# A change to a kernel

A Trainium2 kernel in raw Bass. Each change is traced through the code before it is run; then its result is given, and at the end why.

## The inputs

From the reference program:

~~~python
D_MODEL = 1024
BATCH = 1
SEQ = 1024
DEPTH = 1
DEC_BATCH = 8
DEC_SEQ = 1
PAST_LEN = 8192
PAGE_SIZE = 128
D_ATTN = D_MODEL // 2
D_CONV = D_MODEL // 2
N_HEADS = 8
HEAD_DIM = D_ATTN // N_HEADS
N_KV_HEADS = N_HEADS
N_IDX_HEADS = 8
IDX_DIM = 64
TOPK_MAX = 256
CONV_W = 31
N_BUCKETS = 32
MAX_DISTANCE = 128
Q_BLOCK = 128
EPS = 1e-6
D_IN_PROJ = 2 * D_ATTN + 2 * N_KV_HEADS * HEAD_DIM + N_IDX_HEADS * IDX_DIM + IDX_DIM + N_IDX_HEADS + 3 * D_CONV
kernel_name = "hymba_dsa_conformer_decode_step"
_drawn_inputs = setup_inputs
def setup_inputs(seed: int = 0) -> dict:
    key = jax.random.key(seed)
    ks = jax.random.split(key, 20)
    n_pages = PAST_LEN // PAGE_SIZE
    n_phys = (DEC_BATCH * n_pages * 5) // 4
    nrm = jax.random.normal
    f32 = jnp.float32
    x_prompt = nrm(ks[0], (BATCH, SEQ, D_MODEL), f32)
    x_sample = nrm(ks[1], (DEC_BATCH, DEC_SEQ, D_MODEL), f32)
    cache_k = nrm(ks[2], (DEPTH, n_phys, PAGE_SIZE, N_KV_HEADS, HEAD_DIM), f32)
    cache_v = nrm(ks[3], (DEPTH, n_phys, PAGE_SIZE, N_KV_HEADS, HEAD_DIM), f32)
    cache_k_idx = nrm(ks[4], (DEPTH, n_phys, PAGE_SIZE, IDX_DIM), f32)
    state_conv = 0.5 * nrm(ks[5], (DEPTH, DEC_BATCH, CONV_W - 1, D_CONV), f32)
    page_table = jax.random.permutation(ks[6], n_phys)[:DEC_BATCH * n_pages].reshape(DEC_BATCH, n_pages).astype(jnp.int32)
    rel_bias = 0.5 * nrm(ks[7], (N_BUCKETS, N_HEADS), f32)
    norm_g = 1.0 + 0.05 * nrm(ks[8], (DEPTH, D_MODEL), f32)
    w_in = nrm(ks[9], (DEPTH, D_MODEL, D_IN_PROJ), f32) * (D_MODEL ** -0.5)
    q_norm_g = 1.0 + 0.05 * nrm(ks[10], (DEPTH, HEAD_DIM), f32)
    k_norm_g = 1.0 + 0.05 * nrm(ks[11], (DEPTH, HEAD_DIM), f32)
    dw_w = nrm(ks[12], (DEPTH, CONV_W, D_CONV), f32) * (CONV_W ** -0.5)
    dw_b = 0.02 * nrm(ks[13], (DEPTH, D_CONV), f32)
    ln_g = 1.0 + 0.05 * nrm(ks[14], (DEPTH, D_CONV), f32)
    ln_b = 0.02 * nrm(ks[15], (DEPTH, D_CONV), f32)
    w_out = nrm(ks[16], (DEPTH, D_ATTN + D_CONV, D_MODEL), f32) * ((D_ATTN + D_CONV) ** -0.5)
    return {'x_prompt': x_prompt, 'x_sample': x_sample, 'cache_k': cache_k, 'cache_v': cache_v,
            'cache_k_idx': cache_k_idx, 'state_conv': state_conv, 'page_table': page_table,
            'rel_bias': rel_bias, 'norm_g': norm_g, 'w_in': w_in, 'q_norm_g': q_norm_g,
            'k_norm_g': k_norm_g, 'dw_w': dw_w, 'dw_b': dw_b, 'ln_g': ln_g, 'ln_b': ln_b,
            'w_out': w_out}
def setup_inputs(seed=0):
    import zlib
    import numpy as np
    out = dict(_drawn_inputs(seed))
    spreads = {}
    factors = {'rel_bias': 3.054, 'q_norm_g': 8.0, 'dw_b': 5.588, 'ln_g': 3.714, 'ln_b': 8.0}
    for name, (base, spread) in spreads.items():
        noise = np.random.default_rng([zlib.crc32(name.encode()), seed]).standard_normal(out[name].shape)
        drawn = base * np.exp(spread * noise) if base else spread * noise
        out[name] = jnp.asarray(drawn.astype(out[name].dtype))
    for name, factor in factors.items():
        out[name] = (out[name] * factor).astype(out[name].dtype)
    return out
~~~

## The kernel

This version passes the check below. Parts that the changes do not touch are left out, as marked.

~~~python
import concourse.bass as bass
from concourse import mybir
F32 = mybir.dt.float32
BF16 = mybir.dt.bfloat16
U16 = mybir.dt.uint16
U32 = mybir.dt.uint32
I32 = mybir.dt.int32
ALU = mybir.AluOpType
ACT = mybir.ActivationFunctionType
AXX = mybir.AxisListType.X
P = 128
D = 1024
KC = D // P
SEQ = 1024
NT = SEQ // P
# ... lines 16 to 26 left out
CW = 31
# ... lines 28 to 101 left out
        before = [(self.ds[u], self.n[u]) for u in self.units if self.n[u] and self.units[u] & self.units[unit]]
# ... lines 103 to 105 left out
    def full(self, tag):
        u, n = self.at[tag]
        return self.fs[u], n
# ... lines 109 to 115 left out
def build(nc, offs, x_prompt, x_sample, cache_k, cache_v, cache_ki, state_conv, page_table, rel_bias, norm_g,
# ... lines 117 to 168 left out
    gcT = sb("gcT", [P, 4, SEQ], F32, rGC)
# ... lines 170 to 175 left out
    conv = uT[:, :, CW - 1:CW - 1 + SEQ]
# ... lines 177 to 288 left out
    plan = PsumPlan(nc, units)
# ... lines 290 to 324 left out
    snew_ready = sem("snew_ready")
    drelu_done = sem("drelu_done")
    scd_out = [sem(f"scd_out{i}") for i in range(2)]
    sd_in = sem("sd_in")
    qz_ready = sem("qz_ready")
    relu_used = sem("relu_used")
    causal_done = sem("causal_done")
    masks_done = sem("masks_done")
    cand_ready = sem("cand_ready")
    act_counted = sem("act_counted")
    pool_step = sem("pool_step")
    ki_stored = sem("ki_stored")
    uzero_done = sem("uzero_done")
    last_rows_read = sem("last_rows_read")
    un_out = sem("un_out")
    u_done = sem("u_done")
    taps_done = sem("taps_done")
    chunk_out = sem("conv_chunk_out")
    chain_s = sem("dve_chain")
    zs_in = sem("zs_in")
    st_in = sem("st_in")
    d_step = {n: sem(f"d_{n}") for n in ("eqtot", "tot", "onehot", "idx", "isn", "bias", "u", "st", "cs", "ln", "lg", "negmax",
                                        "exp", "p", "mk", "rs", "mixa", "kuse")}
    kv_in = [sem(f"kv_in{i}") for i in range(3)]
    nmx_ready = sem("nmx_ready")
    exp_done = sem("exp_done")
    pv_done = sem("pv_done")
    at_ready = sem("at_ready")
    lnc = sem("ln_centered")
    lnq = sem("ln_squared")
    lnn = sem("ln_normed")
    lna = sem("ln_act")
    mixc_done = sem("mixc_done")
    x_again = [sem(f"x_again{i}") for i in range(2)]
    y_out = [sem(f"y_out{i}") for i in range(2)]
    NQ = [(g, t) for g in ("k", "q") for t in range(NT + 1)]
    SR = ["qi", "v", "ga"]
    TP3 = ROWS // 3
    PIECES = 12
    def piece_rows(m):
        a = m % 3 * TP3
        return a, min(TP3, SEQ - a)
    STEPS = [(i, h) for i in range(NT) for h in range(H)]
    IX = [(i, h) for i in range(2, NT) for h in range(H)]
# ... lines 369 to 379 stand in the diff
        return min(len(EV), (r + 1) * 9 // 10)
    def zn_stored(n):
        return 16 * sum(1 for j in range(n % 2, n + 1, 2) if NQ[j][0] == "k" or NQ[j][1] == NT)
    block = nc.Block()
    block.__enter__()
    @block.tensor
    def _(pe):
        seen = {}
        def wait(s, v):
            if seen.get(s.name, 0) < v:
                seen[s.name] = v
                pe.wait_ge(s, v)
        def begin(tag, unit):
            for s, v in plan.take(tag, unit):
                wait(s, v)
            return pt(tag)
        def mm(out, lhsT, rhs, start=True, stop=True):
            return nc.tensor.matmul(out, lhsT, rhs, start=start, stop=stop)
        def tr(out, in_, n=P):
            return nc.tensor.transpose(out, in_, ident[0:n, 0:n])
        wait(const_in, 16)
        for t in range(NT):
            wait(x_normed, t + 1)
            for half in range(2):
                o = begin(("xt", t, half), f"b{(2 * t + half) % 4}")
                for k in range(4):
                    last = tr(o[:, k * P:(k + 1) * P], xn[:, t, (4 * half + k) * P:(4 * half + k + 1) * P])
                last.then_inc(plan.fill_sem(("xt", t, half)), 1)
        wait(x_normed, NT + 1)
        o = begin(("xt", NT, 0), "b4")
        for k in range(KC):
            last = tr(o[:, k * NB:(k + 1) * NB], xs[:, k * P:(k + 1) * P], NB)
        last.then_inc(plan.fill_sem(("xt", NT, 0)), 1)
        wait(chan_in, 16 * 4)
        o = begin("chw", "b5")
        for c in range(4):
            last = tr(o[:, c * (CW + 3):(c + 1) * (CW + 3)], rows34[:, c * P:(c + 1) * P], CW + 3)
        last.then_inc(plan.fill_sem("chw"), 1)
        ring = [0]
        def natural(g, t):
            gi = ORDER.index(g)
            n = COLS[g][1]
            wait(w_in_sem[gi % 2], 16 * (gi // 2 + 1))
            for half in range(2 if t < NT else 1):
# ... lines 424 to 439 left out
        def back_to_rows(g):
# ... lines 441 to 443 left out
            for c in range(4):
                last = tr(o[0:NB, c * P:(c + 1) * P], sx[:, c, :])
            last.then_inc(plan.fill_sem(("z", g, NT)), 1)
        def ki_transpose(t):
            wait(*plan.drained(("z", "kw", t)))
            o = begin(("kt", t), f"b{4 + t % 2}")
            tr(o[:, 0:P], kiN[:, t, :, :].rearrange("p a d -> p (a d)")).then_inc(plan.fill_sem(("kt", t)), 1)
# ... lines 451 to 459 left out
        def last_rows(c):
            wait(u_done, 3 * c + 3)
            o = begin("cp", "b6") if c == 0 else pt("cp")
            last = tr(o[0:CW - 1, c * P:(c + 1) * P], uT[:, c, SEQ:SEQ + CW - 1])
# ... lines 464 to 470 left out
        for m in range(PIECES):
# ... lines 472 to 474 left out
            if m == 5:
                wait(d_step["u"], 1)
                o = begin("urow", "b7")
                for c in range(4):
                    last = tr(o[0:NB, c * P:(c + 1) * P], sT[:, 1, c, :])
# ... lines 480 to 538 left out
        for c in range(4):
            last = tr(o[:, c * NB:(c + 1) * NB], srow[:, c * P:(c + 1) * P], NB)
# ... lines 541 to 564 left out
        def norm_transpose(n):
            g, t = NQ[n]
            if t == NT:
                return
            wait(zn_ready, n + 1)
            o = begin(("tr", g, t), f"b{4 + n % 2}")
            for c in range(4):
                last = tr(o[:, c * P:(c + 1) * P], zN[:, n % 2, c * P:(c + 1) * P])
            last.then_inc(plan.fill_sem(("tr", g, t)), 1)
        def mean_of(tag, c_ap, n, unit, stat):
            o = begin((stat, tag), unit)
            for c in range(4):
                last = mm(o[:, 0:n], const("mean"), c_ap[:, c], c == 0, c == 3)
            last.then_inc(plan.fill_sem((stat, tag)), 1)
        def sl(half):
            return slice(half * 512, (half + 1) * 512)
        def row_variances(half):
            wait(lnq, half + 1)
            o = begin(("vc", half), f"b{6 + half}")
            for j in range(4):
                for c in range(4):
                    last = mm(o[:, j:j + 1], lnsq[:, c, j * P:(j + 1) * P], const("mean")[:, 0:1], c == 0, c == 3)
            last.then_inc(plan.fill_sem(("vc", half)), 1)
        def spread_rows(half):
            wait(d_step["rs"], 1)
            o = begin(("rs", half), f"b{6 + half}")
            for j in range(4):
                a = 4 * half + j
                last = mm(o[:, j * P:(j + 1) * P], rst[:, a:a + 1].broadcast_to([P, P]), ident)
            last.then_inc(plan.fill_sem(("rs", half)), 1)
        for n, (g, t) in enumerate(NQ):
            natural(g, t)
            if n == 2:
                equal_before()
            if n >= 3:
                norm_transpose(n - 3)
            if n == 3:
                chosen_before()
            if 5 <= n <= 8:
                for s in range(4 * (n - 5), 4 * (n - 4)):
                    rank_row(s)
            if 9 <= n <= 10:
                rank_pages(2 * (n - 9))
                rank_pages(2 * (n - 9) + 1)
            if n == 11:
# ... lines 610 to 618 stand in the diff
            norm_transpose(n)
        tcount = [0]
        def t_unit():
            tcount[0] += 1
            return f"b{4 + tcount[0] % 2}"
        def scores(n):
            i, h = STEPS[n]
            wait(qz_ready, len(IX) + n + 1)
            begin(("S", n), (("b0", "b2") if i < 4 else ("SA", "SB"))[n % 2])
            L = (i + 1) * P
            o = pair_of(("S", n), L)
            for a in range(0, L, 512):
                b = min(a + 512, L)
                last = mm(o[:, a:b], qz[:, h % 2, n // 2 % 2, :], kT[:, h // 2, a:b])
            last.then_inc(plan.fill_sem(("S", n)), 1)
        def probs_transpose(n):
            i, h = STEPS[n]
            wait(exp_done, n + 1)
            for grp in range(0, i + 1, 4):
                o = begin(("pt", n, grp), t_unit())
                for kb in range(grp, min(grp + 4, i + 1)):
                    last = tr(o[:, (kb - grp) * P:(kb - grp + 1) * P], Pm[n % 3][:, kb * P:(kb + 1) * P])
                last.then_inc(plan.fill_sem(("pt", n, grp)), 1)
        def values(n):
            i, h = STEPS[n]
            if h == 0:
                begin(("o", i), "b6")
            o = pt(("o", i))
            for grp in range(0, i + 1, 4):
                wait(*plan.drained(("pt", n, grp)))
            for kb in range(i + 1):
                last = mm(o[:, h * HD:(h + 1) * HD], PTs[:, n % 2, kb * P:(kb + 1) * P], V[:, kb, h * HD:(h + 1) * HD],
                          kb == 0, kb == i)
            if h == H - 1:
                last.then_inc(plan.fill_sem(("o", i)), 1)
            else:
                last.then_inc(pv_done, 1)
        def mix_transpose(i):
            wait(at_ready, i + 1)
            o = begin(("mt", i), t_unit())
            for c in range(4):
                last = tr(o[:, c * P:(c + 1) * P], attn[:, c * P:(c + 1) * P])
            last.then_inc(plan.fill_sem(("mt", i)), 1)
        def small_transposes(tag, src, sem_v, n_in, width):
            wait(*sem_v)
            o = begin(tag, "b7")
            for c in range(4):
                last = tr(o[:, c * width:(c + 1) * width], src[:, c * P:(c + 1) * P], n_in)
            last.then_inc(plan.fill_sem(tag), 1)
        def decode_piece(n):
# ... lines 669 to 688 left out
            if n == 34:
                wait(d_step["lg"], 1)
                o = begin("lt", "b7")
                for tl in range(2):
                    last = tr(o[0:64, tl * P:(tl + 1) * P], LG[:, tl].rearrange("p b h -> p (b h)"))
                last.then_inc(plan.fill_sem("lt"), 1)
            if n == 38:
                wait(d_step["p"], 1)
                o = begin("pT", "b7")
                for tl in range(2):
                    last = tr(o[:, tl * 64:(tl + 1) * 64], LT[:, tl * P:(tl + 1) * P], 64)
# ... lines 700 to 702 left out
                mm(o[0:NB, 0:8], const("s64t", 64), s64[:, 8:16]).then_inc(plan.fill_sem("pn"), 1)
            if 41 <= n < 49:
                b = n - 41
                wait(*plan.drained("pT"))
                o = begin(("pv", b), t_unit())
                for tl in range(2):
                    s = 16 + 2 * b + tl
                    wait(kv_in[s % 3], 16 * (s // 3 + 1))
                    last = mm(o[0:NB, :], Pn[:, tl, b * 8:b * 8 + 8], KVr[:, s % 3, :], tl == 0, tl == 1)
                last.then_inc(plan.fill_sem(("pv", b)), 1)
            if 42 <= n < 50:
                b = n - 42
                if b == 0:
                    begin("att", "b7")
                wait(d_step["mk"], b + 1)
                last = mm(pt("att")[0:NB, :], const("e8", NB)[:, b * 8:b * 8 + 8], mk[:, b % 2, :], b == 0, b == NB - 1)
                if b == NB - 1:
                    last.then_inc(plan.fill_sem("att"), 1)
            if n == 52:
                small_transposes("mixa", zsr[:, 2, :], (d_step["mixa"], 1), NB, NB)
        wo = W[:].rearrange("p a k n -> p (a k n)").rearrange("p (k n) -> p k n", n=D)
        def project(u, k, unit):
            t, half = Y[u]
            rows = P if t < NT else NB
            if k == 0:
                wait(wout_in, 16)
                wait(mixc_done, 3 if t == NT else 2)
                wait(*plan.drained("mixa" if t == NT else ("mt", t)))
                begin(("y", u), unit)
            if t == NT:
                m = mixS[:, k, :]
            elif k < 4:
                m = qT[:, k, t * P:(t + 1) * P]
            else:
                m = conv[:, k - 4, t * P:(t + 1) * P]
            last = mm(pt(("y", u))[0:rows, :], m, wo[:, k, sl(half)], k == 0, k == KC - 1)
            if k == KC - 1:
                last.then_inc(plan.fill_sem(("y", u)), 1)
        for n in range(len(STEPS) + 3):
            if n < len(STEPS):
                scores(n)
            if 2 <= n <= len(STEPS) + 1:
                probs_transpose(n - 2)
            if n >= 3:
# ... lines 747 to 753 stand in the diff
        for u in range(YEARLY, len(Y)):
            if Y[u] == (NT - 1, 0):
                mix_transpose(NT - 1)
            for k in range(KC):
                project(u, k, f"b{u % 4}")
    @block.scalar
    def _(act):
        def copy(out, in_, tag, scale=1.0, func=ACT.Copy):
            act.wait_ge(*plan.full(tag))
            nc.scalar.activation(out, in_, func, scale=scale).then_inc(plan.drain_sem(tag), 1)
        def x_out(t):
            for half in range(2):
                copy(xT[:, 4 * half:4 * half + 4, t * P:(t + 1) * P], pt(("xt", t, half)).rearrange("p (k n) -> p k n", k=4), ("xt", t, half))
        act.wait_ge(cleared, 1)
        for t in range(NT + 1):
            act.wait_ge(x_in[t], 16)
            src = xn[:, t, :] if t < NT else xs[:, :]
            n = P if t < NT else NB
            if t:
                act.wait_ge(x_sq, t)
            nc.scalar.activation(sqj[0:n, :], src, ACT.Square, accum_out=ss[0:n, t:t + 1]).then_inc(x_sq, 1)
            if t >= 5:
                x_out(t - 5)
        for t in range(4, NT):
            x_out(t)
        copy(xT[:, :, SEQ:ROWS], pt(("xt", NT, 0))[:, 0:KC * NB].rearrange("p (k n) -> p k n", k=KC), ("xt", NT, 0))
        copy(chw[:].rearrange("p c w -> p (c w)"), pt("chw")[:, 0:4 * (CW + 3)], "chw")
        def ki_out(t):
            copy(kiT[:, t * P:(t + 1) * P], pt(("kt", t))[:, 0:P], ("kt", t))
        for t in range(NT + 1):
            tag = ("z", "kw", t)
            act.wait_ge(*plan.full(tag))
            if t < NT:
                nc.scalar.activation(kiN[:, t], pt(tag)[:, 0:HD].unsqueeze(1).broadcast_to([P, 2, HD]), ACT.Copy)
                nc.scalar.activation(wI[:, t, :], pt(tag)[:, HD:HD + 8], ACT.Copy, scale=8 ** -0.5).then_inc(plan.drain_sem(tag), 1)
            else:
                nc.scalar.activation(kiS[:, :], pt(tag)[0:NB, 0:HD], ACT.Copy)
                nc.scalar.activation(wS[:, :], pt(tag)[0:NB, HD:HD + 8], ACT.Copy, scale=8 ** -0.5).then_inc(plan.drain_sem(tag), 1)
            if t >= 2:
                ki_out(t - 2)
        ki_out(NT - 1)
        for h in range(H):
            copy(tprow[:, h, :], pt(("tp", h))[:, 0:FW], ("tp", h))
# ... lines 797 to 885 left out
        def evacuate(g, m):
# ... lines 887 to 899 left out
            if g == "gc":
                a, n = piece_rows(m)
                piece_out(g, m, gcT[:, m // 3, a:a + n], sT[:, 3], ACT.Silu)
# ... lines 903 to 906 left out
            act.wait_ge(cand_ready, r + 1)
            for j, i in enumerate((7, 6, 2)):
                s = sc(i)
                last = nc.scalar.activation(sgj[:, j, 0:s.shape[1]], s, ACT.Sign, bias=candn[:, j:j + 1].bitcast(F32),
                                            accum_out=acnt[:, j:j + 1])
            last.then_inc(act_counted, 1)
            while ev < evacuated_after(r):
                evacuate(*EV[ev])
                ev += 1
        while ev < len(EV):
            evacuate(*EV[ev])
            ev += 1
        def norm_out(n):
            g, t = NQ[n]
            if t < NT:
                dst = kT if g == "k" else qT
                if n == NT + 1:
                    act.wait_ge(d_step["bias"], 1)
                    act.wait_ge(masks_done, 1)
                if n == NT + 5:
                    act.wait_ge(*plan.full(("vc", 1)))
                copy(dst[:, :, t * P:(t + 1) * P], pt(("tr", g, t)).rearrange("p (c n) -> p c n", c=4), ("tr", g, t),
                     scale=1.0 if g == "k" else HD ** -0.5)
        def squares(n, c_ap, sq_ap):
            act.wait_ge(lnc, n + 1)
            for c in range(4):
                last = nc.scalar.activation(sq_ap[:, c], c_ap[:, c], ACT.Square)
            last.then_inc(lnq, 1)
        def silus(n, c_ap):
            act.wait_ge(lnn, n + 1)
            for c in range(4):
                last = nc.scalar.activation(c_ap[:, c], c_ap[:, c], ACT.Silu, scale=chw[:, c, CW + 1:CW + 2], bias=chw[:, c, CW + 2:CW + 3])
            last.then_inc(lna, 1)
        def half_of(n):
            return conv[:, :, n * 512:(n + 1) * 512]
        for n, (g, t) in enumerate(NQ):
            act.wait_ge(*plan.full(("z", g, t)))
            if n:
                act.wait_ge(nsq_used, n)
            else:
                act.wait_ge(d_step["eqtot"], 1)
            r = P if t < NT else NB
            nc.scalar.activation(nsq[0:r, :], pt(("z", g, t))[0:r, :], ACT.Square).then_inc(nsq_done, 1)
            if n >= 3:
# ... lines 951 to 961 stand in the diff
            i, h = STEPS[n]
            L = (i + 1) * P
            act.wait_ge(nmx_ready, n + 1)
            nc.scalar.activation(Pm[n % 3][:, 0:L], Pm[n % 3][:, 0:L], ACT.Exp, bias=mx[:, n % 4, 1:2],
                                 accum_out=sums[:, n:n + 1]).then_inc(exp_done, 1)
        def probs_out(n):
            i, h = STEPS[n]
            for grp in range(0, i + 1, 4):
                w = min(4, i + 1 - grp) * P
                if n >= 2:
                    j = n - 2
                    if j % H == H - 1:
                        act.wait_ge(*plan.full(("o", j // H)))
                    else:
                        act.wait_ge(pv_done, j - j // H + 1)
                copy(PTs[:, n % 2, grp * P:grp * P + w], pt(("pt", n, grp))[:, 0:w], ("pt", n, grp))
        def mix_out(i):
            copy(qT[:, :, i * P:(i + 1) * P], pt(("mt", i)).rearrange("p (c n) -> p c n", c=4), ("mt", i))
        def flat(x):
            return x[:].rearrange("p c b -> p (c b)")
        def decode_piece(n):
            if n in (15, 16):
                half = n - 15
                copy(stT[:, :, half * 120:(half + 1) * 120], pt(("st", half))[:, 0:480].rearrange("p (c r) -> p c r", c=4), ("st", half))
            if n == 20:
                squares(2, cS, cSq)
            if n == 23:
                silus(2, cS)
            if n == 36:
                act.wait_ge(d_step["negmax"], 1)
                nc.scalar.activation(LT[:, :], LT[:, :], ACT.Exp, bias=s64[:, 3:4], accum_out=s64[:, 4:5]).then_inc(d_step["exp"], 1)
            if n == 39:
                copy(flat(Pn), pt("pT")[:, 0:P], "pT")
        for n in range(len(STEPS) + 2):
            if n % H == 6 and n > H:
                mix_out(n // H - 1)
            if n >= 2:
# ... lines 999 to 1005 stand in the diff
        steps = [0]
        vec = nc.vector
        def link(ins):
            steps[0] += 1
            ins.then_inc(chain_s, 1)
            v.wait_ge(chain_s, steps[0])
        def rsqrt(y, a, t):
            link(vec.tensor_scalar(y.bitcast(U32), a.bitcast(U32), 1, None, ALU.logical_shift_right))
            link(vec.tensor_scalar(y.bitcast(I32), y.bitcast(I32), -1.0, float(0x5f3759df), ALU.mult, ALU.add))
            for _ in range(3):
                link(vec.scalar_tensor_tensor(t, a, -0.5, y, ALU.mult, ALU.mult))
                link(vec.tensor_tensor(t, t, y, ALU.mult))
                link(vec.scalar_tensor_tensor(y, t, 1.5, y, ALU.add, ALU.mult))
        vec.memset(ss[:], 1.0).then_inc(cleared, 1)
        link(vec.memset(Qb[:].rearrange("p a b c d -> p (a b c d)"), 0.0))
        for j, i in enumerate((7, 6, 2)):
            link(vec.memset(halfn[:, j:j + 1], (i + 1) * P / 2.0))
        link(vec.memset(bit[:], 1 << 30))
        v.wait_ge(small_in, 16 * 6)
        for a, b in ((0, 2), (2, 5), (5, NT + 1)):
            v.wait_ge(x_sq, b)
            link(vec.tensor_scalar(ss[:, a:b], ss[:, a:b], 1.0 / D, EPS, ALU.mult, ALU.add))
            rsqrt(rst[:, a:b], ss[:, a:b], rtm[:, a:b])
            for t in range(a, b):
                r = P if t < NT else NB
                x = xn[:, t, :] if t < NT else xs[:, :]
                vec.scalar_tensor_tensor(x, x, rst[0:r, t:t + 1], gB[0:r, :], ALU.mult, ALU.mult).then_inc(x_normed, 1)
        v.wait_ge(pt_in, 32)
        link(vec.tensor_copy(pageF[:], pageI[:]))
        for ch in range(8):
            last = vec.tensor_scalar(pidx[:, ch, :], pageF[:], 8.0, float(ch), ALU.mult, ALU.add)
        last.then_inc(pidx_ready, 1)
        link(vec.tensor_copy(PTf[:, 0:4], ptN[:]))
        v.wait_ge(const_in, 16)
        link(vec.tensor_copy(PTf[:, 4:5], const("segbase")))
        v.wait_ge(*plan.drained(("z", "kw", NT)))
        vec.tensor_copy(wrep[:], wS[:, :].unsqueeze(1).broadcast_to([NB, 16, 8])).then_inc(wb_ready, 1)
        def cached_turn(n):
            for ch in range(4 * n, 4 * n + 4):
                v.wait_ge(cin_in[ch % 4], 16 * (ch // 4 + 1))
                if ch >= 4:
                    v.wait_ge(ct_used, ch - 3)
                vec.transpose(ct[:, ch % 4, :], cin[:, ch % 4, :]).then_inc(ct_ready, 1)
        cached_turn(0)
# ... lines 1050 to 1242 left out
        def norm(n):
# ... lines 1244 to 1252 left out
            if n >= 2:
                g2, t2 = NQ[n - 2]
                if t2 < NT:
                    v.wait_ge(*plan.full(("tr", g2, t2)))
                if g2 == "k" or t2 == NT:
                    v.wait_ge(zn_out[n % 2], zn_stored(n - 2))
            vec.tensor_tensor(o, z, nrs[0:r, :].unsqueeze(2).broadcast_to([r, H, HD]), ALU.mult).then_inc(plan.drain_sem(("z", g, t)), 1)
            v.wait_ge(*plan.drained(("z", g, t)))
            gain = gqB[0:r, 0 if g == "k" else 1, :].unsqueeze(1).broadcast_to([r, H, HD])
            vec.tensor_tensor(o, o, gain, ALU.mult).then_inc(zn_ready, 1)
        def center(n, tag, c_ap, w):
            v.wait_ge(*plan.full(("mn", tag)))
            m = pt(("mn", tag))[:, 0:w].unsqueeze(1).broadcast_to([P, 4, w])
            vec.tensor_tensor(c_ap, c_ap, m, ALU.subtract).then_inc(plan.drain_sem(("mn", tag)), 1)
            v.wait_ge(*plan.drained(("mn", tag)))
            vec.memset(dsc[:, 5:6], 0.0).then_inc(lnc, 1)
        def spread(tag, c_ap, w, r, t):
            v.wait_ge(*plan.full(("vr", tag)))
            vp = pt(("vr", tag))[:, 0:w]
            link(vec.tensor_scalar(vp, vp, EPS, None, ALU.add))
            rsqrt(r, vp, t)
            vec.tensor_tensor(c_ap, c_ap, r.unsqueeze(1).broadcast_to([P, 4, w]), ALU.mult).then_inc(plan.drain_sem(("vr", tag)), 1)
            v.wait_ge(*plan.drained(("vr", tag)))
            vec.memset(dsc[:, 6:7], 0.0).then_inc(lnn, 1)
        def gate(n, c_ap, g_ap, out):
            v.wait_ge(lna, n + 1)
            vec.tensor_tensor(out, c_ap, g_ap, ALU.mult).then_inc(mixc_done, 1)
        def half_of(x, n):
            return x[:, :, n * 512:(n + 1) * 512]
        for n in range(len(NQ)):
            norm(n)
            if 2 <= n <= 7:
                mask(n - 2)
            if n == 0:
                chosen()
            if n == 1:
                ranks()
            if 2 <= n <= 5:
                for s in range(4 * (n - 2), 4 * (n - 1)):
                    positions(s)
            if 6 <= n <= 7:
                pages(2 * (n - 6))
                pages(2 * (n - 6) + 1)
            if n == 7:
                addresses()
            if n == 8:
                for h in range(H):
                    key_bias(h)
# ... lines 1301 to 1307 stand in the diff
                    vec.tensor_scalar(ss[:, 4 * half:4 * half + 4], pt(tag)[:, 0:4], EPS, None, ALU.add).then_inc(plan.drain_sem(tag), 1)
# ... lines 1309 to 1315 stand in the diff
                    vec.tensor_tensor(c_ap, c_ap, pt(("rs", half)).unsqueeze(1).broadcast_to([P, 4, 512]), ALU.mult) \
# ... lines 1317 to 1324 stand in the diff
                link(vec.memset(s64[:], 0.0))
                link(vec.tensor_tensor(zsr[:, 3, :], zsr[:, 0, :], zsr[:, 1, :], ALU.mult))
                v.wait_ge(own_bias_in, 16)
                link(vec.reduce_sum(pn8[:, 0:8], zsr[:, 3, :].rearrange("p (h d) -> p h d", h=H), AXX))
                vec.scalar_tensor_tensor(pn8[:, 0:8], pn8[:, 0:8], HD ** -0.5, rb0[:, :], ALU.mult, ALU.add).then_inc(d_step["ln"], 1)
            if n == 17:
                for half in range(2):
                    v.wait_ge(*plan.drained(("st", half)))
                for c in range(4):
                    sp = stP[:].rearrange("p (b w) -> p b w", b=NB)
                    link(vec.tensor_tensor(sp, stT[:, c, :].rearrange("p (b w) -> p b w", b=NB),
                                           chw[:, c, 0:CW - 1].unsqueeze(1).broadcast_to([P, NB, CW - 1]), ALU.mult))
                    link(vec.reduce_sum(cS[:, c, :], sp, AXX))
                    link(vec.scalar_tensor_tensor(cS[:, c, :], sT[:, 1, c, :], chw[:, c, CW - 1:CW], cS[:, c, :], ALU.mult, ALU.add))
                    last = vec.tensor_scalar(cS[:, c, :], cS[:, c, :], chw[:, c, CW:CW + 1], None, ALU.add)
                    if c < 3:
                        link(last)
                last.then_inc(d_step["cs"], 1)
            if n == 19:
                center(2, "s", cS[:], NB)
            if n == 22:
                spread("s", cS[:], NB, rS[:, 0, :], rS[:, 1, :])
            if n == 24:
                gate(2, cS[:], sT[:, 3], mixS[:, 4:8, :])
            if 23 <= n < 31:
                b = n - 23
                for tl in range(2):
                    s = 2 * b + tl
                    v.wait_ge(*plan.full(("qb", b)))
                    v.wait_ge(kv_in[s % 3], 16 * (s // 3 + 1))
                    vec.tensor_tensor(prod[:], KVr[:, s % 3, :], pt(("qb", b)), ALU.mult).then_inc(d_step["kuse"], 1)
                    v.wait_ge(d_step["kuse"], s + 1)
                    last = vec.reduce_sum(LG[:, tl, b, :], prod[:].rearrange("p (h d) -> p h d", h=H), AXX)
                    if tl == 1:
                        last.then_inc(plan.drain_sem(("qb", b)), 1)
                        v.wait_ge(*plan.drained(("qb", b)))
                    else:
                        link(last)
            if n == 31:
                vec.scalar_tensor_tensor(LG[:].rearrange("p t b h -> p (t b h)"), LG[:].rearrange("p t b h -> p (t b h)"), HD ** -0.5,
                                         LB[:].rearrange("p t b h -> p (t b h)"), ALU.mult, ALU.add).then_inc(d_step["lg"], 1)
                v.wait_ge(*plan.full("isn"))
                vec.tensor_copy(s64[:, 0:1], pt("isn")[0:64, 0:1]).then_inc(plan.drain_sem("isn"), 1)
            if n == 32:
# ... lines 1369 to 1405 left out
                vec.memset(dsc[:, 4:5], 0.0).then_inc(d_step["mk"], 1)
            if n == 50:
                v.wait_ge(*plan.full("att"))
                vec.tensor_tensor(zsr[:, 2, :], zsr[:, 2, :], pt("att")[0:NB, :], ALU.add).then_inc(plan.drain_sem("att"), 1)
                v.wait_ge(*plan.drained("att"))
                vec.memset(dsc[:, 7:8], 0.0).then_inc(d_step["mixa"], 1)
            if n == 53:
                v.wait_ge(*plan.full("mixa"))
                vec.tensor_tensor(mixS[:, 0:4, :].rearrange("p c b -> p (c b)"), pt("mixa")[:, 0:32], sT[:, 2].rearrange("p c b -> p (c b)"),
                                  ALU.mult).then_inc(plan.drain_sem("mixa"), 1)
        def attn_out(i):
            link(vec.reciprocal(rs8[:], sums[:, i * H:(i + 1) * H]))
            v.wait_ge(*plan.full(("o", i)))
            if i >= 1:
                v.wait_ge(*plan.full(("mt", i - 1)))
            vec.tensor_tensor(attn[:].rearrange("p (h d) -> p h d", h=H), pt(("o", i)).rearrange("p (h d) -> p h d", h=H),
                              rs8[:].unsqueeze(2).broadcast_to([P, H, HD]), ALU.mult).then_inc(plan.drain_sem(("o", i)), 1)
            v.wait_ge(*plan.drained(("o", i)))
            vec.tensor_tensor(attn[:], attn[:], GA[:, i, :], ALU.mult).then_inc(at_ready, 1)
        def residual(u):
            t, half = Y[u]
            r = P if t < NT else NB
            v.wait_ge(x_again[u % 2], 16 * (u // 2 + 1))
            v.wait_ge(*plan.full(("y", u)))
            vec.tensor_tensor(GA[0:r, u % 2, :], GA[0:r, u % 2, :], pt(("y", u))[0:r, :], ALU.add).then_inc(plan.drain_sem(("y", u)), 1)
        for m in range(PIECES - 4, PIECES):
            v.wait_ge(*plan.drained(("zt", "gc", m)))
        v.wait_ge(zn_out[0], zn_stored(16))
        v.wait_ge(zn_out[1], zn_stored(17))
        v.wait_ge(tp_in, 16)
        for n, (i, h) in enumerate(STEPS):
            L = (i + 1) * P
            bw = min(BAND, L)
            m = sc(i) if i >= 2 else (cmask[:, P:2 * P] if i == 0 else cmask)
            if h == 3 and i >= 1:
                v.wait_ge(exp_done, i * H)
                attn_out(i - 1)
            v.wait_ge(*plan.full(("S", n)))
            s = pair_of(("S", n), L)
            link(vec.tensor_tensor(s[:, L - bw:L], s[:, L - bw:L], TP[:, h, BAND - bw:BAND], ALU.add))
            if n >= 3:
                i3 = STEPS[n - 3][0]
                v.wait_ge(*plan.full(("pt", n - 3, i3 // 4 * 4)))
            vec.tensor_tensor_reduce(out=Pm[n % 3][:, 0:L], in0=s, in1=m, scale=1.0, scalar=-3.0e38, op0=ALU.add, op1=ALU.max,
# ... lines 1450 to 1456 stand in the diff
        attn_out(NT - 1)
        for u in range(YEARLY, len(Y)):
            residual(u)
    @block.gpsimd
    def _(g):
        pool = nc.gpsimd
        pool.memset(qz[:].rearrange("p a b n -> p (a b n)"), 0.0).then_inc(pool_step, 1)
        pool.memset(uT[:, :, 0:CW - 1], 0.0).then_inc(uzero_done, 1)
        g.wait_ge(pidx_ready, 1)
        pages_ap = cache_ki.rearrange("a n (c k) d -> (a n c) (k d)", c=8)
        def load_cached(n):
            for ch in range(4 * n, 4 * n + 4):
                if n == 0:
                    for t in range(NT):
                        for half in range(2):
                            g.wait_ge(*plan.full(("xt", t, half)))
                else:
                    g.wait_ge(ct_ready, ch - 3)
                pool.indirect_dma_start(out=cin[:, ch % 4, :], out_offset=None, in_=pages_ap,
                                        in_offset=bass.IndirectOffsetOnAxis(ap=pidx[:, ch % 8, ch // 8:ch // 8 + 1], axis=0),
                                        bounds_check=NPHYS * 8 - 1, oob_is_err=False).then_inc(cin_in[ch % 4], 16)
        def loaded(n):
            for k in range(4):
                g.wait_ge(cin_in[k], 16 * n)
        load_cached(0)
        load_cached(1)
        loaded(2)
        for m in range(PIECES):
            a, n = piece_rows(m)
            g.wait_ge(*plan.drained(("zt", "glua", m)))
            g.wait_ge(*plan.drained(("zt", "glub", m)))
            d = uT[:, m // 3, CW - 1 + a:CW - 1 + a + n]
            pool.tensor_tensor(d, d, glua_r[:, m % 2, 0:n], ALU.mult).then_inc(u_done, 1)
        g.wait_ge(u_done, PIECES)
        for n in range(2, 8):
            load_cached(n)
        loaded(8)
        pool.memset(cmask, 0.0).then_inc(pool_step, 1)
        g.wait_ge(pool_step, 2)
        pool.affine_select(out=cmask[:, P:2 * P], in_=cmask[:, P:2 * P], compare_op=ALU.is_ge, fill=MASKED, base=0,
                           pattern=[[-1, P]], channel_multiplier=1).then_inc(pool_step, 1)
        for i in range(2, NT):
            g.wait_ge(relu_used, (i - 1) * H)
            d = sc(i)[:, i * P:(i + 1) * P]
            pool.affine_select(out=d, in_=d, compare_op=ALU.is_ge, fill=NEG, base=0, pattern=[[-1, P]],
                               channel_multiplier=1).then_inc(causal_done, 1)
        g.wait_ge(masks_done, 1)
        pool.memset(qz[:].rearrange("p a b n -> p (a b n)"), 0.0).then_inc(pool_step, 1)
        g.wait_ge(pool_step, 4)
        def gather(s):
            src = cache_k if s < 16 else cache_v
            col = (s % 2) * 8 + (s % 16) // 2
            if s == 0:
# ... lines 1510 to 1515 stand in the diff
                g.wait_ge(*plan.full(("pv", (s - 19) // 2)))
            pool.indirect_dma_start(out=KVr[:, s % 3, :], out_offset=None, in_=src.rearrange("a n k h d -> (a n k) (h d)"),
                                    in_offset=bass.IndirectOffsetOnAxis(ap=idx[:, col:col + 1], axis=0),
                                    bounds_check=NPHYS * PAGE - 1, oob_is_err=False).then_inc(kv_in[s % 3], 16)
        gathered = 0
        for n, (i, h) in enumerate(STEPS):
            r = 64 * (h % 2)
            if h == 0:
                g.wait_ge(*plan.drained(("tr", "q", i)))
            if n >= 4:
                g.wait_ge(*plan.full(("S", n - 4)))
            pool.tensor_copy(qz[r:r + 64, h % 2, n // 2 % 2, :], qT[r:r + 64, h // 2, i * P:(i + 1) * P]).then_inc(qz_ready, 1)
            new = [s for s in range(gathered, 32) if GATHER_AT[s] <= n]
            if new:
                g.wait_ge(qz_ready, len(IX) + n + 1)
            for s in new:
                gather(s)
            for s in new:
                g.wait_ge(kv_in[s % 3], 16 * (s // 3 + 1))
            gathered += len(new)
    @block.sync
    def _(sp):
        nstore = [0]
        def keep(dst, src):
            sp.dma_start(dst, src).then_inc(store, 16)
            nstore[0] += 1
        for t in range(2):
            sp.dma_start(xn[:, t, :], x_prompt[0, t * P:(t + 1) * P, :]).then_inc(x_in[t], 16)
        sp.dma_start(gB[:, :], norm_g[0:1, :].broadcast_to([P, D])).then_inc(small_in, 16)
        sp.dma_start(rb[:, :], rel_bias).then_inc(small_in, 16)
        sp.dma_start(gqB[:, 0, :], kg[0:1, :].broadcast_to([P, HD])).then_inc(small_in, 16)
        sp.dma_start(gqB[:, 1, :], qg[0:1, :].broadcast_to([P, HD])).then_inc(small_in, 16)
        sp.dma_start(oneh[:, :], consts[0:NBK, offs["onehot"][0]:offs["onehot"][0] + FW]).then_inc(small_in, 16)
        sp.dma_start(selnew[:, :], consts[0:NB, NC:NC + P]).then_inc(small_in, 16)
        sp.dma_start(Cc[:, :], consts[:, 0:NC]).then_inc(const_in, 16)
        for t in range(2, NT):
            sp.dma_start(xn[:, t, :], x_prompt[0, t * P:(t + 1) * P, :]).then_inc(x_in[t], 16)
        sp.dma_start(xs[:, :], x_sample[:, 0, :]).then_inc(x_in[NT], 16)
        for j, src in enumerate((dw_w[0], dw_b, ln_g, ln_b)):
            dst = rows34[0:CW, :] if j == 0 else rows34[CW + j - 1:CW + j, :]
            sp.dma_start(dst, src).then_inc(chan_in, 16)
        def load_w(gi):
            g = ORDER[gi]
            a, n = COLS[g]
# ... lines 1560 to 1674 left out
~~~

## The check

Each version is built for the chip and then run in the instruction-level simulator with its race detector on. The run must end, and the outputs must be finite and agree with the reference within bounds. A version can fail by a data race, a semaphore race, a deadlock, NaN or inf, wrong values, a read of memory that it has not written, or a refusal by the build. The simulator fills memory that was never written with NaN and refuses most reads of bytes that still belong to an earlier tile. The race detector takes semaphore waits and drains, with what follows from them, as order. Queue order serves between TensorE's matmuls and transposes, except in the row-tile case below; on another engine it does not order a compute instruction's write after an earlier compute instruction's read, whatever the distance. It also counts as data races, when nothing orders them, two engines on one PSUM bank and 32-partition quadrant, reads included; two matmuls from different row tiles of one tiling mode into one bank and quadrant; and two Pool instructions in which different Q7 cores both read or both write the same 16 partitions, the cores being counted from each operand's start partition. A wait on an engine's compute instruction covers its earlier compute instructions. Most reads of SBUF or PSUM bytes last written under another tensor's name are refused, padding included.

## Change 1, to the kernel above

~~~diff
--- before.py
+++ after.py
@@ -369,11 +369,12 @@
     EV = [("v", m) for m in range(9)] + [("ga", m) for m in range(9)] + [("gc", m) for m in range(PIECES)]
     BITS = 31
     NTAP = 4 * CW
+    LEAD = 8
     Y = [(t, half) for t in [0, 1, NT] + list(range(2, NT)) for half in range(2)]
     YEARLY = 4
     Y_FROM, Y_RATE = 20, 3
     Y_ADD = [Y_FROM + (8 * u + 7) // Y_RATE + 1 for u in range(YEARLY)]
-    GATHER_AT = [11, 11, 11] + [24 + (s - 3) // 2 for s in range(3, 19)] + [42 + (s - 19) // 2 for s in range(19, 32)]
+    GATHER_AT = [3, 3, 3] + [24 - LEAD + (s - 3) // 2 for s in range(3, 19)] + [42 - LEAD + (s - 19) // 2 for s in range(19, 32)]
     def cached_before(n):
         return min(8, (n + 1) // 5)
     def evacuated_after(r):
@@ -610,9 +611,9 @@
                 wait(chunk_out, 4)
                 mean_of(0, conv[:, :, sl(0)], 512, "b6", "mn")
                 mean_of(1, conv[:, :, sl(1)], 512, "b7", "mn")
-            if n in (12, 14):
-                row_variances((n - 12) // 2)
-            if n == 15:
+            if n in (13, 15):
+                row_variances((n - 13) // 2)
+            if n == 16:
                 spread_rows(0)
                 spread_rows(1)
         for n in range(len(NQ) - 3, len(NQ)):
@@ -747,7 +748,7 @@
                 values(n - 3)
             if n % H == 5 and n > H:
                 mix_transpose(n // H - 1)
-            decode_piece(n)
+            decode_piece(n + LEAD)
             for q in range(Y_RATE * (n - Y_FROM), Y_RATE * (n - Y_FROM + 1)):
                 if 0 <= q < KC * YEARLY:
                     project(q // KC, q % KC, f"b{1 + 2 * (q // KC % 2)}")
@@ -951,11 +952,11 @@
                 norm_out(n - 3)
             if n == 10:
                 squares(0, half_of(0), lnsq)
-            if n == 12:
+            if n == 13:
                 act.wait_ge(*plan.full(("vc", 0)))
                 squares(1, half_of(1), lnsq)
-            if 14 <= n <= 15:
-                silus(n - 14, half_of(n - 14))
+            if 15 <= n <= 16:
+                silus(n - 15, half_of(n - 15))
         for n in range(len(NQ) - 3, len(NQ)):
             norm_out(n)
         def exps(n):
@@ -999,7 +1000,7 @@
                 probs_out(n - 2)
             if n < len(STEPS):
                 exps(n)
-            decode_piece(n)
+            decode_piece(n + LEAD)
         mix_out(NT - 1)
     @block.vector
     def _(v):
@@ -1301,7 +1302,7 @@
             if n == 9:
                 center(0, 0, half_of(conv, 0), 512)
                 center(1, 1, half_of(conv, 1), 512)
-            if n == 12:
+            if n == 13:
                 for half in range(2):
                     tag = ("vc", half)
                     v.wait_ge(*plan.full(tag))
@@ -1309,7 +1310,7 @@
                     v.wait_ge(*plan.drained(tag))
                 rsqrt(rst[:, 0:8], ss[:, 0:8], rtm[:, 0:8])
                 vec.memset(dsc[:, 4:5], 0.0).then_inc(d_step["rs"], 1)
-            if n == 13:
+            if n == 14:
                 for half in range(2):
                     c_ap = half_of(conv, half)
                     v.wait_ge(*plan.full(("rs", half)))
@@ -1317,8 +1318,8 @@
                         .then_inc(plan.drain_sem(("rs", half)), 1)
                     v.wait_ge(*plan.drained(("rs", half)))
                     vec.memset(dsc[:, 6:7], 0.0).then_inc(lnn, 1)
-            if 15 <= n <= 16:
-                gate(n - 15, half_of(conv, n - 15), half_of(gcT, n - 15), half_of(conv, n - 15))
+            if 16 <= n <= 17:
+                gate(n - 16, half_of(conv, n - 16), half_of(gcT, n - 16), half_of(conv, n - 16))
         def decode_piece(n):
             if n == 11:
                 v.wait_ge(zs_in, 16 * 3)
@@ -1450,7 +1451,7 @@
                                      accum_out=mx[:, n % 4, 0:1]).then_inc(plan.drain_sem(("S", n)), 1)
             v.wait_ge(*plan.drained(("S", n)))
             vec.tensor_scalar(mx[:, n % 4, 1:2], mx[:, n % 4, 0:1], -1.0, None, ALU.mult).then_inc(nmx_ready, 1)
-            decode_piece(n)
+            decode_piece(n + LEAD)
             if n in Y_ADD:
                 residual(Y_ADD.index(n))
         v.wait_ge(exp_done, len(STEPS))
@@ -1510,6 +1511,7 @@
                 g.wait_ge(d_step["idx"], 1)
                 for k in range(2):
                     g.wait_ge(zn_out[k], zn_stored(16 + k))
+                    g.wait_ge(*plan.full(("tr", "q", NT - 2 + k)))
             if 3 <= s < 19:
                 g.wait_ge(d_step["kuse"], s - 2)
             elif s >= 19:
~~~

### Trace

1. Hunks in order.
   - Constants: `LEAD = 8`. `GATHER_AT` becomes 3,3,3, then 16+(s-3)//2, then 34+(s-19)//2. This moves the `KVr` slots s%3 and the `kv_in` semaphores.
   - TensorE, NQ loop: `row_variances` moves from 12,14 to 13,15 and `spread_rows` from 15 to 16 (b6, b7, `lnsq`, `rst`).
   - TensorE, STEPS loop: `decode_piece(n + LEAD)` (b7, t_unit banks b4/b5, `kv_in`).
   - ScalarE, NQ loop: `squares(1)` moves from 12 to 13, `silus` from 14,15 to 15,16 (`lnsq`, `conv`, `lnq`, `lna`).
   - ScalarE, STEPS loop: `decode_piece(n + LEAD)`.
   - VectorE, NQ loop: the variance block moves from 12 to 13, the `rs` multiply from 13 to 14, `gate` from 15,16 to 16,17.
   - VectorE, STEPS loop: `decode_piece(n + LEAD)` (`zsr`, `prod`, `LG`, `d_step`).
   - Pool: at s == 0, new waits on `plan.full(("tr", "q", NT - 2 + k))`.

2. Are any decode pieces dropped? TensorE runs n = 0..66, so pieces 8..74; ScalarE 0..65, pieces 8..73; VectorE 0..63, pieces 8..71. The printed VectorE pieces begin at 11 and end at 53. ScalarE's run from 15 to 39. TensorE's printed ones run from 34 to 52, and its first ones are left out. The first printed consumer of a TensorE piece is ScalarE's `if n in (15, 16)` on `st`. Nothing printed lies below 8.

3. Layer-norm chain, first half. NQ[0..8] are k, NQ[9..17] are q. VectorE n=9 `center` waits for `mn`, filled at TensorE n=11, and raises `lnc`. ScalarE n=10 `squares(0)` raises `lnq` to 1. TensorE n=13 waits `lnq` 1 after `natural(13)` and `norm_transpose(10)`; that transpose needs `zn_ready` 11, from VectorE `norm(10)`, which lies past the center. `begin(("vc", 0), b6)` needs `mn` 0 drained, done in `center`. This closes.

4. Second half: can VectorE n=13, which waits for both `vc` fills, block TensorE n=15 from reaching `row_variances(1)`? Before that call TensorE needs `norm_transpose(12)`, hence `zn_ready` 13, given by VectorE `norm(12)`. Bank b4 must be drained of tr 10: ScalarE n=13 does `norm_out(10)` ahead of `squares(1)`. `squares(1)` waits `vc` 0, filled at TensorE n=13, and gives `lnq` 2. No cycle.

5. `spread_rows` at TensorE n=16 waits `d_step["rs"]`, from VectorE n=13. Ahead of it stands `norm_transpose(13)`, needing `zn_ready` 14; `norm(13)` runs before the variance block in that VectorE trip. Bank b5 needs tr 11 drained by ScalarE n=14, whose preceding waits need only VectorE through `norm(13)` and z 14. VectorE n=14 then finds `rs` full and raises `lnn` to 2.

6. ScalarE n=15: `norm_out(12)`, then `silus(0)` on `lnn` 1; n=16: `norm_out(13)`, then `silus(1)`. VectorE n=16 does `norm(16)`, which needs ScalarE's square of n=16, issued after `silus(0)` and before `silus(1)`; then `gate(0)` waits `lna` 1. At n=17 `norm(17)` needs the square of n=17, after `silus(1)`; `gate(1)` waits `lna` 2. Counts 1 and 2 are met in order, and `len(NQ)` is 18, so gate 17 does run.

7. Does the unchanged guard in `norm_out`, `if n == NT + 5: act.wait_ge(*plan.full(("vc", 1)))`, still cover the later variance read? It fires for n=13 at ScalarE trip 16; the fill is at TensorE trip 15, which step 4 shows reachable without it. The columns of `qT` for q tiles 4..7 are thus written after the read of `lnsq`. `squares(1)`'s write at trip 13 precedes it. Tiles 0..3 are not guarded: `norm_out(10)` now precedes `squares(1)` rather than following it. Whether `lnsq` shares those bytes stands on left-out lines. Before the change `norm_out(10)` ran at trip 13 with no printed wait on the `vc` 1 read, so sharing with tile 1 would have had to show there. That suggests the shared bytes start at tile 4.

8. Gather of s=0..2 at Pool step 3. Before, step 11 had passed `plan.full(("S", n - 4))` for S 7, which follows every TensorE transpose and, through the drains of earlier S, VectorE's NQ loop. At step 3 the `n >= 4` wait has not occurred. What does `KVr` overwrite? The `zn_out` waits show it lies over `zN`. zn_stored(16) counts even j 0,2,4,6,8 = 80; zn_stored(17) counts 1,3,5,7,17 = 80.
   The remaining readers of `zN` are the transposes of NQ[15] = (q,6) in slot 1 and NQ[16] = (q,7) in slot 0. NT-2 and NT-1 name exactly these, so the new wait covers them, and earlier transposes by TensorE order.

9. `KVr` has three slots, `zN` two. Is the third slot over something still in use? Its place is left out. Plausible neighbours in VectorE's `norm` are ordered: the store of NQ[17] follows `zn_ready` 18, which covers VectorE through `norm(17)`. `gate(1)` comes after that point, so an overlay on `gcT` would be exposed; but `gcT` is declared in `rGC`, and no printed line puts `KVr` there. This remains a residual risk, not a finding.

10. tr (q,6) and (q,7) are issued after TensorE's NQ loop, needing `zn_ready` and ScalarE drains; neither needs Pool beyond its work of earlier phases. `idx` comes from VectorE n=7. Closed.

11. Middle gathers. s=3 at Pool step 16 waits `kuse` 1, from VectorE piece 23 at step 15; that step needs only qz 15, already issued. VectorE step 16 (b=1) needs s=3, gathered at Pool step 16 after qz 16. s=18 at step 23 waits `kuse` 16, from VectorE step 22 (b=7). s=19 at 34 waits pv 0, TensorE piece 41 at step 33. s=31 at 40 waits pv 6, TensorE step 39; TensorE step 40 uses it. Each slot keeps its wait.

12. Phases within a head block: `LEAD` equals H = 8, so `mix_transpose` at n%8==5, `mix_out` at 6 and `attn_out` at h==3 meet pieces of the same residue as before. The block index i is one lower. Pieces 41..48 now meet steps 33..40; transposes there are of steps 31..38, one group at 31 and two later. `t_unit` alternates by count and `begin` waits on the plan, so b4/b5 stay ordered.

13. Early projections stay at steps 20..30 on b1/b3, now beside pieces 28..38 instead of 20..30. Does their wait order cross? `Y_ADD` is 23,26,28,31. TensorE step 26 (piece 34) waits `lg`, raised in VectorE step 23 before `residual(0)`. TensorE step 30 (piece 38) waits `p`, whose VectorE line is left out; `residual(2)` at 28 needs y 2, finished at TensorE step 27. No printed cycle. `project` for t < NT waits `mixc_done` 2, from gates 0 and 1; gate 2 at step 16 comes after them on VectorE, so count 3 still means all.

14. VectorE piece 11 now blocks step 3 on `zs_in` and `own_bias_in`; `st_in` moves likewise. The sync queue's waits for those loads are left out, and so are the addresses of `zsr`, `stT`, `prod`, `LG`. No printed line ties these loads to an S step after 3.

15. Forecast: no printed line yields a cycle, a lost wait or a changed value. The riskiest access is the gather into `KVr` at step 3 over `zN`, closed by `g.wait_ge(*plan.full(("tr", "q", NT - 2 + k)))` with the `zn_out` waits. Should it fail, an overlay in a left-out allocation, hence a data race, is the likeliest way. A pass is expected.

Verdict before the run: it passes the check (chance of passing: 71 in 100).

### Result

The version passed the check.

## Why change 1 passed

A near version failed with a data race:

~~~text
RaceCondition: Single-core race (core 0)
WRITE(KVr_94) without proper synchronization with prior op READ(zN_85) which is PE instruction #1221, but this WRITE is only synchronized with PE instructions through #1220. The current op is SDMA packets on SWDGE queue 0 (qPoolDynamic) engines 0,1,2,3,4,5,6,7,8,9,10,11,12,13,14,15 (#32 on engine 0).
Prior Instruction I-1768 :  PE Matmult wait:S[psum_drained_b4]>=21 out=[dt.float32@ps_set+2048:[[4096, 128], [1, 128]]] in=[dt.float32@Cc_120_set:[[600, 128], [1, 128]], dt.float32@zN_85_set:[[1024, 128], [1, 128]]] start_tensor_calc=True stop_tensor_calc=True is_transpose=True tile_size=(128, 128) tile_position=(0, 0) 
[cut]
~~~

From that version to this one:

~~~diff
--- before.py
+++ after.py
@@ -1512,4 +1512,5 @@
                 for k in range(2):
                     g.wait_ge(zn_out[k], zn_stored(16 + k))
+                    g.wait_ge(*plan.full(("tr", "q", NT - 2 + k)))
             if 3 <= s < 19:
                 g.wait_ge(d_step["kuse"], s - 2)
~~~

The place most easily broken is the first gather into `KVr`. `GATHER_AT` moves gathers 0 to 2 from Pool step 11 to step 3.

At step 11 Pool had passed `g.wait_ge(*plan.full(("S", n - 4)))` for S 7. TensorE issues S 7 after its last `norm_transpose`, so that wait covered every TensorE read of `zN`. At step 3 the guard `if n >= 4` is false.

The `zn_out` waits cover less. The store of NQ[17] follows `norm(17)`, which waits for the fill of `("tr", "q", 6)`, NQ[15]. Nothing there orders the transposes of NQ[16], which is (q, 7), slot 0, bank b4.

The near version's message fits exactly. The unordered reader is PE #1221, a transpose from `zN_85` that waits on `psum_drained_b4`. The write to `KVr_94` was ordered only through #1220, likely the last transpose of NQ[15].

The differing line adds `plan.full(("tr", "q", NT - 2 + k))`; with k = 1 it waits for NQ[16]. With k = 0 it repeats order already held.

The rule comes from the check's text and the message: a write needs order through semaphore waits or drains after another engine's earlier read, and a wait on an engine's compute instruction covers its earlier compute instructions. No chip run is shown.

The trace in hindsight. The forecast was right, and step 8 decided it.

Step 8 is false in "The remaining readers of `zN` are the transposes of NQ[15] = (q,6) in slot 1 and NQ[16]". NQ[15] was already ordered through `norm(17)` and its store; of these two only NQ[16] was exposed.

Step 11 is false in "that step needs only qz 15". `kuse` 1 in piece 23 also waits for `qb` 0 and for `kv_in[0]` at 16, the gather issued at Pool step 3. No cycle follows.

Step 7's place for `lnsq`, step 9's third slot, step 10's source of `idx` and step 14's loads rested on left-out lines. The pass shows no race or deadlock there under this check.

To carry over. When a gather into reused memory is moved to an earlier loop step, check which conditional waits have not yet run there, and whether the remaining waits reach the last reader of the old tensor.
